# A change to a kernel

A Trainium2 kernel in raw Bass. Each change is traced through the code before it is run; then its result is given, and at the end why.

## The inputs

From the reference program:

~~~python
D_MODEL = 1024
BATCH = 1
SEQ = 256
DEPTH = 2
N_A_LAYERS = DEPTH // 2
N_B_LAYERS = DEPTH - N_A_LAYERS
HEAD_DIM = 64
RWKV_HEADS = D_MODEL // HEAD_DIM
DECAY_LORA = 64
AAA_LORA = 64
GATE_LORA = 160
ATTN_HEADS = D_MODEL // HEAD_DIM
KV_HEADS = 4
GROUP = ATTN_HEADS // KV_HEADS
WINDOW = 128
BLOCK = 128
D_FF = 2816
CONV_WIDTH = 3
RMS_EPS = 1e-6
GN_EPS = 64e-5
NEG_INF = -1e30
N_MIXERS = 2
CHUNK = 128
GMLP_WIDTH = 2 * D_MODEL
GMLP_GROUPS = 8
GMLP_GROUP_DIM = GMLP_WIDTH // GMLP_GROUPS
FOX_HEAD_DIM = 64
FOX_HEADS = D_MODEL // FOX_HEAD_DIM
FOX_WIDTH = FOX_HEADS * FOX_HEAD_DIM
Q_BLOCK = 128
D_FF_2 = 4 * D_MODEL
N_GMLP = (DEPTH + 1) // 2
N_FOX = DEPTH // 2
LN_EPS = 1e-5
_drawn_inputs = setup_inputs
def setup_inputs(seed=0):
    out = dict(first_inputs(seed))
    for name, value in second_inputs(seed + 1).items():
        if name != "x":
            out[name + "_2"] = value
    return out
def setup_inputs(seed=0):
    import zlib
    import numpy as np
    out = dict(_drawn_inputs(seed))
    spreads = {}
    factors = {'w_decay1': 8.0,
     'w_decay2': 8.0,
     'sinks': 5.565,
     'conv_b': 3.408,
     'gmlp_ln_g_2': 8.0,
     'gmlp_ln_b_2': 8.0,
     'fox_q_g_2': 30.947,
     'fox_k_g_2': 33.54,
     'mix_norm_g_2': 5.824,
     'mlp_norm_g_2': 3.805}
    for name, (base, spread) in spreads.items():
        noise = np.random.default_rng([zlib.crc32(name.encode()), seed]).standard_normal(out[name].shape)
        drawn = base * np.exp(spread * noise) if base else spread * noise
        out[name] = __import__('jax').numpy.asarray(drawn.astype(out[name].dtype))
    for name, factor in factors.items():
        out[name] = (out[name] * factor).astype(out[name].dtype)
    return out
~~~

## The kernel

This version passes the check below. Parts that the changes do not touch are left out, as marked.

~~~python
from contextlib import ExitStack
import concourse.bass as bass
from concourse import mybir
ACT = mybir.ActivationFunctionType
ALU = mybir.AluOpType
F32 = mybir.dt.float32
F32R = mybir.dt.float32r
AXX = mybir.AxisListType.X
P = 128
T = 256
NT = T // P
D = 1024
NF = D // P
H = 16
HD = 64
# ... lines 16 to 26 left out
S_R, S_K, S_A, S_W, S_H, S_X, S_MA, S_MB = 0, 2048, 4096, 6144, 8192, 10248, 12296, 14344
# ... lines 28 to 30 left out
AT_S, AT_PT, AT_ST = 12288, 13440, 14208
# ... lines 32 to 36 left out
    slots, at = [], {}
# ... lines 38 to 42 left out
        at[name] = len(slots)
# ... lines 44 to 84 left out
    phase("fo", [d(A["fox_w_out_2"][0], 256 * q) for q in range(4)])
    mlp(1)
    return slots, at
def core_stages():
    def order(text):
        return [(w[:-2], int(w[-2]), int(w[-1])) for w in text.split()]
    return order("""
# ... lines 92 to 99 stand in the diff
    slots, at = weight_stream(A)
    special = [n for n, s in enumerate(slots) if s[0] in ("L1A", "L1G", "L2", "G2", "KEPT")]
    def unit0(n):
        return 2 * (n - sum(s < n for s in special))
    unit_slot = [(n, j) for n in range(len(slots)) if n not in special for j in range(2)]
    stages = core_stages()
    stage_no = {s: k for k, s in enumerate(stages)}
    with ExitStack() as ctx:
        def sb(name, shape, dt=F32):
# ... lines 109 to 111 left out
        x_sb = sb("x_sb", [P, NT, D])
        xs = sb("xs", [P, NT, D])
        raw = sb("raw", [P, RAW, 2048])
        uhi = sb("uhi", [P, RING, 1024], F32R)
        ulo = sb("ulo", [P, RING, 1024], F32R)
        xn_hi = sb("xn_hi", [P, NF, T], F32R)
        xn_lo = sb("xn_lo", [P, NF, T], F32R)
        xm_hi = sb("xm_hi", [P, NF, T], F32R)
        xm_lo = sb("xm_lo", [P, NF, T], F32R)
        sc_ = sb("scratch", [P, SCRATCH])
        gb = sb("gb", [P, 3, D])
        vec = sb("vec", [P, 640])
        ident = sb("ident", [P, P])
        ones = sb("ones", [P, P])
        bones = sb("bones", [P, P])
        causal = sb("causal", [P, P])
        tm = sb("tm", [P, 6, HD])
        stat = sb("stat", [P, 48])
        epsc = sb("epsc", [P, 4])
        lh = sb("lh", [P, T])
        tg = sb("tg", [P, 2, T])
        sm = sb("sm", [P, 128])
        ps = ctx.enter_context(nc.psum_tensor("ps", [P, 4096], F32))
        def S(off, n=2048):
            return sc_[:, off:off + n]
        def bank(b, n=512, off=0):
            return ps[:, 512 * b + off:512 * b + off + n]
        def acc(tok, half=None, base=0):
            if half is None:
                return ps[:, 512 * base + 1024 * tok:512 * base + 1024 * tok + 1024]
            return bank(base + 2 * tok + half)
# ... lines 143 to 149 left out
        rep = xs[:, 0, 2 * T:2 * T + P]
# ... lines 151 to 157 left out
        fqs = stat[:, 40:41]
        YG = gb[:, 0:2, :]
# ... lines 160 to 162 left out
        def by_head(ap):
            return ap.rearrange("p (h i) -> p h i", i=HD)
        def by_pair(ap):
            return ap.rearrange("p (j u i) -> p j u i", u=2, i=HD)
# ... lines 167 to 170 left out
        def core_buf(g, name):
            r, c = core_at(g)
            return by_head(r[:, c + 512 * CORE_SLOT[name]:c + 512 * CORE_SLOT[name] + 512])
# ... lines 174 to 182 left out
        def ra_view(u, jt, c):
            v = sc_[64 * u:64 * u + 64, 0:16384].rearrange("p (a b) -> p a b", b=8192)
            return v[:, :, T * jt + c.start:T * jt + c.stop]
        def core_kept(n, g, name):
            if n:
                v = f3(S(S_K if name == "ArbT" else S_A))[:, 4 * g:4 * g + 4, 0:P]
                return v.rearrange("p j (u t) -> p j u t", t=HD)
# ... lines 190 to 196 stand in the diff
                   "ya": (("A4", "A4T"), ("A4I", "Y")), "xz": (("A8I", "Y"), ("Y", "A8I")),
                   "l": (("Xn", "AoT"), ("AoT", "Xn")), "lz": (("L", "LT"), ("LTI", "Z")), "z2": (("L2I", "Z1"),)}
# ... lines 199 to 219 stand in the diff
                ring_total[b] += 1
                ring_use[k].append(ring_total[b])
        head_cols = xs[:, 0, 0:T].rearrange("p (f c) -> p f c", c=32)
        head_rows = xs[:, 1, :].rearrange("p (f c) -> p f c", c=P)
        k_squares = gb[:, 0:2, :].rearrange("p g (f t) -> p (g f) t", t=T)
        def swa_kz(g, u):
            return S(W_KZ).rearrange("p (g u t) -> p g u t", u=2, t=T)[:, g, u, :]
# ... lines 227 to 285 left out
        core_ps = sem("core_ps")
        moved = [sem(f"moved{b}") for b in range(8)]
# ... lines 288 to 370 left out
        def split_hi(act, m, i=None):
# ... lines 372 to 378 left out
            nc.scalar.activation(ring_unit(uhi, m, n), raw_unit(n, j), ACT.Copy).then_inc(hi_done, 1)
# ... lines 380 to 394 left out
        def mm(o, l, r, start, stop):
            return nc.tensor.matmul(o, l, r, start=start, stop=stop, skip_group_check=True)
# ... lines 397 to 451 left out
        def _(sp):
            for n in range(NT):
                sp.dma_start(x_sb[:, n, :], A["x"][0][P * n:P * n + P, :]).then_inc(x_in[n], 16)
            def load(n, i=None):
# ... lines 456 to 458 left out
                if n >= RAW:
# ... lines 460 to 467 left out
                    if at["v"] <= o < at["v"] + 4:
                        for g in range(2):
                            k = stage_no[("z2", 1, g)]
                            for b, use in zip(ring_bank[k], ring_use[k]):
                                sp.wait_ge(moved[b], use)
                        late = (None, ("u", 2, 0), ("st", 2, 0), ("rs", 3, 1))[o - at["v"]]
                        if late is not None:
                            sp.wait_ge(core_ps, stage_no[late] + 1)
# ... lines 476 to 535 left out
        def _(pool):
            steps = [0]
            def step(ins):
                steps[0] += 1
                ins.then_inc(pool_step, 1)
                pool.wait_ge(pool_step, steps[0])
# ... lines 542 to 605 left out
            def row(dst, src, s):
                n = src.shape[-1]
                pool.dma_start(dst, src.to_broadcast([P, n])).then_inc(s, 16)
# ... lines 609 to 627 left out
            pool.dma_start(S(AT_SINK, H), A["sinks"][0:1, :].to_broadcast([P, H])).then_inc(aux_in, 16)
# ... lines 629 to 634 left out
            pool.dma_start(S(G_LG, 2048), A["gmlp_ln_g_2"][0:1, :].to_broadcast([P, 2048])).then_inc(aux_in, 16)
            pool.dma_start(S(G_LB, 2048), A["gmlp_ln_b_2"][0:1, :].to_broadcast([P, 2048])).then_inc(aux_in, 16)
# ... lines 637 to 664 left out
        def _(pe):
# ... lines 666 to 764 left out
            for tok in range(NT):
                for half in range(2):
                    mm(acc(tok, half), tg0[:, P * tok:P * tok + P], g2[:, 512 * half:512 * half + 512], True, False)
# ... lines 768 to 771 left out
            for tok in range(NT):
                for half in range(2):
                    i = 2 * tok + half
                    last = mm(acc(tok, half), tg1[32 * i:32 * i + 32, P * tok:P * tok + P],
# ... lines 776 to 779 left out
            def wait_moved(stage):
                k = stage_no[stage]
                for b, use in zip(ring_bank[k], ring_use[k]):
                    pe.wait_ge(moved[b], use)
            rt, kt_, bt, at_ = (f3(S(q)) for q in (S_R, S_K, S_A, S_H))
            def core(name, i, g):
                k = stage_no[(name, i, g)]
                for b, use in zip(ring_bank[k], ring_use[k]):
                    if use > 1:
                        pe.wait_ge(moved[b], use - 1)
                    elif b < 4:
                        pe.wait_ge(v_done, 2)
                o = [bank(b) for b in ring_bank[k]]
                halves = [slice(0, 64), slice(64, 128)]
# ... lines 794 to 796 left out
                if name == "bonus":
                    pe.wait_ge(v_done, 2)
                    rk = f3(S(S_W))
                    for tok in range(NT):
                        for f in range(NF):
                            last = mm(o[0][:, 16 * tok + 2 * f:16 * tok + 2 * f + 2], rk[:, f, P * tok:P * tok + P], rks[:, f, :],
                                      True, True)
                elif name in ("sb", "sk"):
                    for j in range(4):
# ... lines 806 to 813 stand in the diff
                    adt = core_buf(g, "AdT")
                    for e in range(8):
                        for h in range(2):
                            hh = halves[h]
                            last = mm(o[0][hh, HD * e:HD * e + HD], adt[hh, e, :], ident[hh, hh], True, True)
                            if e % 2:
                                c = HD * (e // 2)
                                last = mm(o[1][halves[1 - h], c:c + HD], adt[hh, e, :], ident[hh, hh], True, True)
                elif name in CORE_MM:
                    if name == "a2":
                        pe.wait_ge(moved[ring_bank[stage_no[("ad", i, g)]][0]], ring_use[stage_no[("ad", i, g)]][0])
                    if name in CORE_TI:
                        pe.wait_ge(ti_done, ti_stages.index((CORE_TI[name], i, g)) + 1)
                    for j in range(4):
                        for n, (l, r) in enumerate(CORE_MM[name]):
                            for u in range(2):
                                for h in range(2):
                                    e = 2 * j + u
                                    if name == "l":
                                        oo = o[n][halves[h], HD * e:HD * e + HD]
                                    else:
                                        oo = o[u][halves[h ^ u], 256 * n + HD * j:256 * n + HD * j + HD]
                                    last = mm(oo, core_buf(g, l)[halves[h], e, :], core_buf(g, r)[halves[h], e, :], True,
                                              True)
                elif name in ("rv", "yk"):
                    pe.wait_ge(vc_done, i + 1)
                    if name == "yk":
                        for b in (2 * i, 2 * i + 1):
# ... lines 842 to 852 stand in the diff
                            last = nc.tensor.transpose(o[q][:, P * j:P * j + P],
                                                       (bt, kt_)[g][:, 4 * q + j, P * i:P * i + P], ident[:, :])
                else:
                    n, hh, c = i // 2, halves[i % 2], slice(64 * i, 64 * i + 64)
                    if name in ("rs", "ys"):
                        wait_moved(("st", i - 1, g))
                        if name == "rs":
                            wait_moved(("rv", n, g))
                        else:
# ... lines 862 to 880 stand in the diff
                        if name == "y":
                            wait_moved(("sb", n, g))
                            pe.wait_ge(core_ps, stage_no[("ys", i, 1) if i else ("yk", n, 1)] + 1)
                        for j in range(4 * g, 4 * g + 4):
# ... lines 885 to 900 stand in the diff
                    pe.wait_ge(mixlo_done, 2)
                    pe.wait_ge(gate_done, 2)
                if k == 1:
                    pe.wait_ge(proj_done, 16)
                    head_sums(k_squares, 4)
                if k == NF - 1:
                    pe.wait_ge(ops_done, 1)
                    core(*stages[4])
                    core(*stages[5])
                if k == 3:
                    pe.wait_ge(krecip_done, 1)
                    spread(k_norm, 4, core_ps)
            d_gemm(pe, "v", xn_hi, xn_lo, before=before_v)
            for st in stages[6:]:
                core(*st)
                if st == ("u", 3, 1):
# ... lines 917 to 919 left out
            for b in range(4, 8):
                pe.wait_ge(moved[b], ring_total[b])
            m = unit0(at["o"])
            for tok in range(NT):
                t = slice(P * tok, P * tok + P)
# ... lines 925 to 928 left out
                for j in range(5):
# ... lines 930 to 934 left out
                    for half in range(2):
                        c = slice(512 * half, 512 * half + 512)
                        mm(acc(tok, half, 4), xn_hi[:, j, t], wh[:, c], j == 0, False)
                        mm(acc(tok, half, 4), xn_hi[:, j, t], wl[:, c], False, False)
                    for half in range(2):
                        c = slice(512 * half, 512 * half + 512)
# ... lines 941 to 1191 left out
        def _(act):
# ... lines 1193 to 1198 left out
            def step(ins):
                steps[0] += 1
                ins.then_inc(act_step, 1)
                act.wait_ge(act_step, steps[0])
# ... lines 1203 to 1209 left out
            def rms(n, tok):
                A_(xs[:, tok, :], x_sb[:, tok, :], ACT.Square, accum_out=stat[:, tok:tok + 1]).then_inc(sq_done, 1)
# ... lines 1212 to 1214 left out
            def out_rms(k, tok, base):
                n = NT * (NT * k + tok)
                s0, s1, s2 = (stat[:, c + tok:c + tok + 1] for c in (8, 28, 30))
                A_(S(1024 * tok, 512), acc(tok, 0, base), ACT.Square, scale=D ** -0.5, accum_out=s0).then_inc(hsq_done, 1)
# ... lines 1219 to 1224 left out
                A_(stat[:, 10 + tok:11 + tok], s2, ACT.Sqrt, bias=s1).then_inc(hrms_done, 1)
# ... lines 1226 to 1240 left out
            def split_x(s, e, g, dst=xn_hi):
                for b in range(4):
# ... lines 1243 to 1245 left out
                    for f in range(2):
                        src = bank(b, T, T * f)
                        sc = 1.0 if g is None else col(g + 2 * b + f)
                        A_(dst[:, 2 * b + f, :], src, ACT.Copy, scale=sc).then_inc(xhi_done, 1)
# ... lines 1250 to 1284 left out
            for f in range(NF):
# ... lines 1286 to 1288 left out
                A_(xn_hi[:, f, :], f3(S(S_W))[:, f, :], ACT.Copy).then_inc(rhi_done, 1)
# ... lines 1290 to 1292 left out
            A_(lh[64:128, :], bank(7, T)[64:128, :], ACT.Copy).then_inc(lora_done, 1)
            def mixhi(k, src, dst):
                act.wait_ge(mix_done, k)
                A_(dst[:, :, :], f3(S(src)), ACT.Copy).then_inc(mixhi_done, 1)
# ... lines 1297 to 1309 left out
            A_(lh[:, :], bank(5, T), ACT.Copy).then_inc(gpart_done, 1)
# ... lines 1311 to 1322 left out
            def gates():
                act.wait_ge(lo_done, unit0(at["kept"] - RAW) + 2)
                for tok in range(NT):
                    act.wait_ge(gate_ps, tok + 1)
                    A_(gate_kept[:, tok, :], acc(tok), ACT.Copy).then_inc(gate_done, 1)
# ... lines 1328 to 1339 left out
            for tok in range(NT):
                A_(bonus_kept[:, tok, :], acc(tok), ACT.Copy).then_inc(v_done, 1)
            def gn_square(n):
                A_(S(S_MA, 1024), acc(n), ACT.Square).then_inc(ysq_done, 1)
            def gn_root(n):
                act.wait_ge(yvar_done, n + 1)
                A_(stat[:, 32:48], stat[:, 16:32], ACT.Sqrt, bias=epsc[:, 1:2], scale=1.0 / HD).then_inc(ystd_done, 1)
            def gated_hi(tok):
                for b in range(2):
                    act.wait_ge(tr_done, 4 + 2 * tok + b + 1)
                    A_(xn_hi[:, 4 * b:4 * b + 4, P * tok:P * tok + P],
                       bank(2 * tok + b).rearrange("p (f t) -> p f t", t=P), ACT.Copy).then_inc(xhi_done, 2)
            core_act = {"a2": ("A2", "A2T"), "a4": ("A4", "A4T"), "xz": ("Xn", "Z")}
            for k, (name, i, g) in enumerate(stages):
                if name not in (*core_act, "ad", "y1", "l", "z2", "rv", "tok", "u", "bonus"):
                    continue
                act.wait_ge(core_ps, k + 1)
                if name == "bonus":
                    A_(sm[:, 16:48], bank(ring_bank[k][0], 32), ACT.Copy).then_inc(bon_done, 1)
                    act.sem_inc(moved[ring_bank[k][0]], 1)
                    continue
                for q, b in enumerate(ring_bank[k]):
                    o = bank(b)
                    if name == "ad":
                        if q:
                            continue
                        ins = A_(core_buf(g, "Ad"), by_head(o), ACT.Copy)
                    elif name in core_act:
                        ins = A_(core_two(g, core_act[name], q), two(b), ACT.Copy)
                    elif name == "l":
                        ins = A_(core_buf(g, ("L", "LT")[q]), by_head(o), ACT.Copy)
                    elif name == "y1":
                        ins = A_(core_buf(g, "Y").rearrange("p (j u) t -> p j u t", u=2)[:, :, q, :],
                                 by_head(o[:, 0:256]), ACT.Copy)
# ... lines 1374 to 1385 stand in the diff
                if (name, i, g) == ("l", 1, 1):
                    gn_root(0)
                if (name, i, g) == ("u", 2, 1):
                    upto(28)
            gated_hi(0)
            act.wait_ge(core_ps, len(stages))
            gn_square(1)
# ... lines 1393 to 1398 left out
            def conv_ffn(l):
                m0, HP0 = unit0(at[f"ffn{l}"]), l * NP1
                caf = [S(C_A, 512).rearrange("p (f t) -> p f t", t=T), S(C_B, 512).rearrange("p (f t) -> p f t", t=T)]
                def taps(q, i=None):
# ... lines 1403 to 1405 left out
                    for part in range(2):
                        for t in range(2):
                            k = part * 22 + 2 * q + t
                            w = vec[:, bass.ds(V_CW + (3 * l + 2) * 44 + k + c, 1)]
                            last = A_(caf[part][:, t, :], bank(4 + 2 * (q % 2) + part, T, T * t), ACT.Copy, scale=w)
# ... lines 1411 to 1418 left out
                def hid_hi(q, i=None):
# ... lines 1420 to 1423 left out
                    A_(hid(xm_hi, ffn_buf(q)), S(C_H, 512).rearrange("p (f t) -> p f t", t=T), ACT.Copy)\
# ... lines 1425 to 1453 left out
            for tok in range(NT):
# ... lines 1455 to 1457 left out
                A_(S(W_V + 256 * tok, 256), bank(4 + tok, 256, 256), ACT.Copy).then_inc(v_done, 1)
                act.sem_inc(proj_done, 1)
                proj_q[0] += 1
            def swa_keys():
                for b in range(2):
                    act.wait_ge(kt_ps, b + 1)
                    kz = S(W_KZ).rearrange("p (g u t) -> p g u t", u=2, t=T)
                    A_(kz[0:64, 2 * b:2 * b + 2, 0, :], f3(bank(b))[0:64], ACT.Copy).then_inc(kz_done, 1)
            proj("q", f3(S(W_Q)), scale=SCALE, between=swa_keys)
            warm(ACT.Exp)
            def attention(a, name, fox):
                N0, m0 = 16 * a, unit0(at[name])
                st = S(AT_ST, 160).rearrange("p (h k) -> p h k", k=10)
                def half_hi(s):
                    for b in range(2):
                        act.wait_ge(att_ot, 4 * a + 2 * s + b + 1)
                        f = 4 * s + 2 * b
                        A_(xn_hi[:, f:f + 2, :], f3(bank(2 * s + b)), ACT.Copy).then_inc(att_ohi, 1)
                for h in range(H):
# ... lines 1477 to 1481 left out
                    A_(pt[:, 128:384], pt[:, 128:384], ACT.Exp, bias=st[:, h, 3:4],
                       accum_out=st[:, h, 5:6]).then_inc(att_exp, 1)
# ... lines 1484 to 1498 left out
            for h in range(2):
                upto(m + 8 * h + 11)
                act.wait_ge(unit_done, m + 8 * h + 8)
                for tok in range(NT):
                    A_(vg[:, tok, 1024 * h:1024 * h + 1024], acc(tok, base=4 - 4 * h), ACT.Gelu_apprx_tanh,
                       accum_out=stat[:, 16 + 2 * tok + h:17 + 2 * tok + h]).then_inc(gv_done, 1)
# ... lines 1505 to 1507 left out
            for tok in range(NT):
                A_(S((C_A, G_U + 2048)[tok], 2048), vg[:, tok, :], ACT.Square, bias=stat[:, 20 + tok:21 + tok],
                   accum_out=stat[:, 22 + tok:23 + tok]).then_inc(gsq_done, 1)
                upto(mu_ + 5 + tok)
            act.wait_ge(gsq_done, 2)
            A_(stat[:, 24:26], stat[:, 22:24], ACT.Sqrt, bias=epsc[:, 2:3], scale=1.0 / 2048).then_inc(gstd_done, 1)
# ... lines 1514 to 1518 left out
            def gate_hi(q):
# ... lines 1520 to 1522 left out
                A_(hid(xm_hi, q % 3), S(C_H, 512).rearrange("p (f t) -> p f t", t=T), ACT.Copy).then_inc(hhi_done, 1)
# ... lines 1524 to 1563 left out
            def head_squares(m, base):
                act.wait_ge(unit_done, m + 8)
                for tok in range(NT):
                    A_(S(F_V + D * tok, D), acc(tok, base=base), ACT.Square).then_inc(fsq_done, 1)
# ... lines 1568 to 1602 left out
            for tok in range(NT):
                A_(S(F_G + D * tok, D), acc(tok, base=4), ACT.Sigmoid).then_inc(fgate_done, 1)
# ... lines 1605 to 1608 left out
            A_(S(F_V, D), acc(0), ACT.Copy).then_inc(v_done, 1)
# ... lines 1610 to 1614 left out
        def _(dve):
# ... lines 1616 to 1621 left out
            def step(ins):
                steps[0] += 1
                ins.then_inc(dve_step, 1)
                dve.wait_ge(dve_step, steps[0])
                return ins
            TT, TS, STT = nc.vector.tensor_tensor, nc.vector.tensor_scalar, nc.vector.scalar_tensor_tensor
# ... lines 1628 to 1635 left out
            def norm(n, nxt_units=None):
                for tok in range(NT):
                    dve.wait_ge(rms_done, NT * n + tok + 1)
                    step(nc.vector.reciprocal(stat[:, 4 + tok:5 + tok], stat[:, 2 + tok:3 + tok]))
                    for c in ((slice(0, D),), (slice(0, D // 2), slice(D // 2, D)))[tok]:
                        TS(xs[:, tok, c], x_sb[:, tok, c], stat[:, 4 + tok:5 + tok], None, ALU.mult).then_inc(xs_done, 1)
# ... lines 1642 to 1652 left out
            def out_norm(n, nxt_units, k, row, loads, base=0):
                dve.wait_ge(gb_in[row], 16 * loads)
                for tok, (s, v) in enumerate(((tok_ps, n), (unit_done, nxt_units))):
                    dve.wait_ge(s, v)
                    TT(xs[:, tok, 512:1024], acc(tok, 1, base), gb[:, row, 512:1024], ALU.mult).then_inc(hg_half, 1)
# ... lines 1658 to 1694 left out
            def mixlo(k, src, hi, lo):
                dve.wait_ge(mixhi_done, k)
                TT(lo[:, :, :], f3(S(src)), hi[:, :, :].bitcast(F32), ALU.subtract).then_inc(mixlo_done, 1)
# ... lines 1698 to 1741 left out
            TT(S(S_MA).rearrange("p (k t) -> p k t", t=HD), G4,
               sm[:, 48:80].unsqueeze(2).to_broadcast([P, 4 * NF, HD]), ALU.subtract).then_inc(dd_done, 1)
# ... lines 1744 to 1772 left out
            dve.wait_ge(core_ps, 4)
            for q in range(4):
                kk = f3(S(S_H))[:, 2 * q:2 * q + 2, :]
                TT(kk, kk, f3(bank(4 + q)), ALU.mult).then_inc(moved[4 + q], 1)
            upto(22)
            for q in range(4):
                dve.wait_ge(moved[4 + q], 1)
# ... lines 1780 to 1787 left out
            def b16(ap):
                return ap.unsqueeze(2).to_broadcast([P, H, HD])
            def center(n):
# ... lines 1791 to 1793 left out
                mean = stat[:, 16 + 16 * n:32 + 16 * n]
                step(nc.vector.tensor_reduce(mean, h16(v), AXX, ALU.add))
                step(TS(mean, mean, 1.0 / HD, None, ALU.mult))
                TT(h16(xs[:, n, :]), h16(v), b16(mean), ALU.subtract).then_inc(vc_done, 1)
# ... lines 1798 to 1801 left out
            def bonus_add(n):
                dve.wait_ge(gb_in[2], 16)
                TT(bonus_kept[:, n, :], bonus_kept[:, n, :], gb[:, 2, :], ALU.add).then_inc(gnb_done, 1)
# ... lines 1805 to 1807 left out
                step(TT(bonus_kept[:, n, :], bonus_kept[:, n, :], gate_kept[:, n, :], ALU.mult))
            def gain_gate(n):
                dve.wait_ge(gb_in[2], 32)
                step(TT(gate_kept[:, n, :], gate_kept[:, n, :], gb[:, 2, :], ALU.mult))
            def gn_sums(n):
                dve.wait_ge(ysq_done, n + 1)
                nc.vector.tensor_reduce(stat[:, 16:32], h16(S(S_MA, 1024)), AXX, ALU.add).then_inc(yvar_done, 1)
# ... lines 1815 to 1824 stand in the diff
                for c in (slice(0, D),) if n == 0 else (slice(0, D // 2), slice(D // 2, D)):
                    TT(YG[:, n, c], YG[:, n, c], bonus_kept[:, n, c], ALU.add).then_inc(y_done, 1)
            def gated_lo(tok):
                for b in range(2):
                    dve.wait_ge(xhi_done, 4 * tok + 2 * b + 2)
                    c = slice(P * tok, P * tok + P)
                    TT(xn_lo[:, 4 * b:4 * b + 4, c], bank(2 * tok + b).rearrange("p (f t) -> p f t", t=P),
                       xn_hi[:, 4 * b:4 * b + 4, c].bitcast(F32), ALU.subtract).then_inc(xlo_done, 2)
            def beside(stage):
# ... lines 1834 to 1836 left out
                elif stage == ("sb", 1, 1):
                    bonus_times(0)
                    bonus_times(1)
                elif name == "sk" and i == 1:
                    bonus_add(g)
                elif name == "ya" and i == 1:
                    bonus_gate(g)
                elif name == "st" and i == 1:
                    gain_gate(g)
                elif stage == ("rs", 2, 1):
                    gn_sums(0)
                elif stage == ("lz", 1, 1):
                    gn_scale(0)
                    gn_gain(0)
                elif stage == ("st", 2, 1):
                    gn_bonus(0)
                    upto(25)
                elif stage == ("rs", 3, 1):
                    upto(27)
            def heads8(mask):
                return tm[:, mask:mask + 1, :].to_broadcast([P, 4, HD])
            def half_heads(ap, u):
                return ap.rearrange("p (j u) t -> p j u t", u=2)[:, :, u, :]
            def eye(heads):
                return tm[:, 4:5, :].to_broadcast([P, heads, HD])
            for k, (name, i, g) in enumerate(stages):
                if name not in ("sb", "sk", "ad", "a2", "a4", "ya", "l", "lz", "rs", "st"):
                    continue
                o = [bank(b) for b in ring_bank[k]]
                if name == "ad":
                    dve.wait_ge(moved[ring_bank[k][0]], ring_use[k][0])
                    TT(half_heads(core_buf(g, "Y"), 0), half_heads(core_buf(g, "Ad"), 0), eye(4), ALU.add)
                    TT(half_heads(core_buf(g, "Y"), 1), by_head(o[1][:, 0:256]), eye(4), ALU.add)\
                        .then_inc(moved[ring_bank[k][1]], 1)
                    continue
                if name in ("a2", "a4", "l"):
                    for b, use in zip(ring_bank[k], ring_use[k]):
                        dve.wait_ge(moved[b], use)
                    dst, a = {"a2": ("A2I", "A2T"), "a4": ("A4I", "A4T"), "l": ("LTI", "LT")}[name]
                    TT(core_buf(g, dst), core_buf(g, a), eye(8), ALU.add).then_inc(ti_done, 1)
                    continue
                dve.wait_ge(core_ps, k + 1)
                if name in ("ya", "lz"):
                    names = {"ya": ("A8I", "Y"), "lz": ("L2I", "Z1")}[name]
                    for u in range(2):
                        TT(core_two(g, names, u), two(ring_bank[k][u]),
                           tm[:, 4:6, :].unsqueeze(2).to_broadcast([P, 2, 4, HD]), ALU.add)\
                            .then_inc(moved[ring_bank[k][u]], 1)
                    beside((name, i, g))
                    continue
                if name in ("sb", "sk"):
                    v = [o[u].rearrange("p (j k t) -> p j k t", k=2, t=HD) for u in range(2)]
                    if name == "sb":
# ... lines 1890 to 1892 left out
                    for u in range(2):
                        if name == "sk":
                            dst = core_keys()[:, g].rearrange("p (j u) k t -> p j u k t", u=2)[:, :, u]
                            ins = TT(dst, v[u], tm[:, 0:2, :].unsqueeze(1).to_broadcast([P, 4, 2, HD]), ALU.mult)
                        else:
                            TT(half_heads(core_buf(g, "AoT"), u), v[u][:, :, 1, :], heads8(3), ALU.mult)
                            ins = TT(core_kept(i, g, "ArbT")[:, :, u, :], v[u][:, :, 0, :], heads8(0), ALU.mult)
                        ins.then_inc(moved[ring_bank[k][u]], 1)
# ... lines 1901 to 1911 stand in the diff
                if name == "st":
                    js = slice(4 * g, 4 * g + 4)
                    scale = eS[:, js, i:i + 1].to_broadcast([P, 4, HD])
                    if i == 0:
                        ins = TT(S0[:, js], o8[:, js], scale, ALU.mult)
                    else:
                        step(TT(S0[:, js], o8[:, js], S0[:, js], ALU.add))
                        ins = TT(S0[:, js], S0[:, js], scale, ALU.mult)
                ins.then_inc(moved[ring_bank[k][0]], 1)
# ... lines 1921 to 1933 left out
            def conv_ffn(l):
                m0, HP0 = unit0(at[f"ffn{l}"]), l * NP1
                c_ = [S(C_A, 512).rearrange("p (f t) -> p f t", t=T), S(C_B, 512).rearrange("p (f t) -> p f t", t=T)]
                def taps(q, i=None):
                    k, c = (0, 0) if i is None else (2 * i, 4 * i)
                    for back in (1, 2):
                        for part in range(2):
                            dve.wait_ge(tap_mid if back == 1 else tap_one,
                                        2 * k + 2 * (HP0 + q) + 1 + part)
                            for t in range(2):
# ... lines 1944 to 1946 left out
                                last = STT(o, bank(4 + 2 * (q % 2) + part, T, T * t)[:, 0:T - back], w, o,
                                           ALU.mult, ALU.add)
# ... lines 1949 to 1993 left out
            def attention(a, name, fox):
                N0, m0 = 16 * a, unit0(at[name])
                st = S(AT_ST, 160).rearrange("p (h k) -> p h k", k=10)
# ... lines 1997 to 2019 left out
                for h in range(H + 2):
                    if h < H:
# ... lines 2022 to 2030 left out
                        if fox:
                            TS(st[:, h, 2:4], st[:, h, 0:2], -1.0, None, ALU.mult).then_inc(att_nm, 1)
# ... lines 2033 to 2072 left out
            TS(stat[:, 20:22], stat[:, 20:22], -1.0 / 2048, None, ALU.mult).then_inc(gvar_done, 1)
# ... lines 2074 to 2135 left out
            TT(S(F_V), xn_hi[:, :, :].bitcast(F32).rearrange("p f t -> p (f t)"),
               xn_lo[:, :, :].bitcast(F32).rearrange("p f t -> p (f t)"), ALU.add).then_inc(xsum_done, 1)
# ... lines 2138 to 2174 left out
            nc.vector.tensor_tensor_scan(S(F_CUM, T)[0:H, :], ones[0:H, 0:1].to_broadcast([H, T]), z, 0.0,
                                         ALU.mult, ALU.add).then_inc(cum_done, 1)
# ... lines 2177 to 2181 left out
            copy(S(F_V + D, D), acc(1)).then_inc(v_done, 1)
# ... lines 2183 to 2208 left out
~~~

## The check

Each version is built for the chip and then run in the instruction-level simulator with its race detector on. The run must end, and the outputs must be finite and agree with the reference within bounds. A version can fail by a data race, a semaphore race, a deadlock, NaN or inf, wrong values, a read of memory that it has not written, or a refusal by the build. The simulator fills memory that was never written with NaN and refuses most reads of bytes that still belong to an earlier tile.

## Change 1, to the kernel above

~~~diff
--- before.py
+++ after.py
@@ -92,8 +92,8 @@
         kn00 kn10 kn20 kn30 sb00 sb01
         ad00 ad01 bonus00 a200 a201 sk00 y100 a400 y101 a401 sk01 tok00 ya00 ya01 tok01
         rv00 xz00 rv01 xz01 l00 yk00 l01 yk01 lz00 lz01 z200 sb10 z201 sb11
-        u00 u01 ad10 ad11 sv00 st00 sv01 st01 a210 sk10 a211 rs10 rs11 y110 a410 sk11 y111 a411
-        u10 u11 y00 y01 ys10 ys11 tok10 ya10 tok11 ya11 sv10 st10 sv11 st11 rv10 xz10 rv11 xz11 y10 y11
+        sv00 u00 sv01 u01 ad10 ad11 st00 st01 a210 sk10 a211 rs10 rs11 y110 a410 sk11 y111 a411
+        sv10 u10 sv11 u11 y00 y01 ys10 ys11 tok10 ya10 tok11 ya11 st10 st11 rv10 xz10 rv11 xz11 y10 y11
         l10 yk10 l11 yk11 rs20 lz10 rs21 lz11 z210 ys20 z211 ys21
         sv20 u20 sv21 u21 st20 st21 y20 rs30 rs31 ys30 ys31 u30 u31 y21 y30 y31""")
 def build(nc, A, out):
@@ -190,7 +190,7 @@
             r = S(S_W + 512 * (g + 1), 512) if name == "TT" else                 raw[:, (at["v"] + 2 * g + 1) % RAW, 1536:2048]
             return r.rearrange("p (j u t) -> p j u t", u=2, t=HD)
         def core_u(n):
-            return S(S_X + 1024 * n, 1024)
+            return S(S_X + 1024 * n, 1024).rearrange("p (c j i) -> p c j i", c=2, i=HD)
         def core_tok(n, k):
             return S(S_X + 2048 + 2048 * n + 1024 * k, 1024)
         CORE_MM = {"a2": (("AdT", "Ad"), ("Ad", "AdT")), "y1": (("A2I", "Y"),), "a4": (("A2T", "A2"), ("A2", "A2T")),
@@ -199,21 +199,25 @@
         CORE_NEED = {"y1": ["ad"], "a4": ["a2"], "ya": ["y1", "a4"], "xz": ["ya"], "l": ["xz", "sb"],
                      "lz": ["l", "xz"], "z2": ["lz"], "rv": ["sk"], "yk": ["sk"]}
         CORE_TI = {"y1": "a2", "ya": "a4", "lz": "l"}
-        CORE_BANKS = {"rv": 1, "u": 1, "sv": 1, "bonus": 1, "kn": 1, "y": 0, "ys": 0, "yk": 0}
+        CORE_BANKS = {"rs": 1, "u": 1, "sv": 1, "bonus": 1, "kn": 1, "y": 0, "ys": 0, "yk": 0}
         ti_stages = [st for st in stages if st[0] in ("a2", "a4", "l")]
-        ring_bank, ring_use, ring_total = {}, {}, [0] * 8
+        ring_bank, ring_use, ring_total, held = {}, {}, [0] * 8, []
         ring_last = [-8, -7, -6, -5, -12, -11, -10, -9]
         for k, st in enumerate(stages):
             if st[0] == "st":
                 n = stage_no[("sv", st[1], st[2])]
                 ring_bank[k], ring_use[k] = ring_bank[n], ring_use[n]
+                held.remove(ring_bank[k][0])
                 continue
             free = range(8)
             if k < stage_no[("bonus", 0, 0)] or k > stage_no[("yk", 1, 0)]:
                 free = range(4, 8)
             elif k > stage_no[("yk", 0, 0)]:
                 free = range(2, 8)
+            free = [b for b in free if b not in held]
             ring_bank[k] = sorted(free, key=lambda b: ring_last[b])[0:CORE_BANKS.get(st[0], 2)]
+            if st[0] == "sv":
+                held.append(ring_bank[k][0])
             ring_use[k] = []
             for b in ring_bank[k]:
                 ring_last[b] = k
@@ -806,8 +810,9 @@
                         jt = 4 * g + j
                         for h in range(2):
                             for u in range(2):
-                                hh, c = (h + u) % 2, slice(128 * i + 64 * ((h + u) % 2), 128 * i + 64 * ((h + u) % 2) + 64)
-                                last = mm(o[u][halves[hh], 128 * j:128 * j + 128],
+                                hh = h if name == "sb" else (h + u) % 2
+                                c = slice(128 * i + 64 * hh, 128 * i + 64 * hh + 64)
+                                last = mm(o[u][halves[hh ^ u if name == "sb" else hh], 128 * j:128 * j + 128],
                                           (bt if name == "sb" else kt_)[halves[u], jt, c], ra_view(u, jt, c), True, True)
                 elif name == "ad":
                     pe.wait_ge(adt_done, 2 * i + g + 1)
@@ -842,11 +847,22 @@
                             pe.wait_ge(moved[b], ring_total[b])
                     for e in range(8):
                         head = 8 * g + e
-                        for hh in halves:
-                            oo = o[0][hh, HD * e:HD * e + HD] if name == "rv" else                                 bank(2 * i + e % 2)[hh, HD * (head // 2):HD * (head // 2) + HD]
+                        for h, hh in enumerate(halves):
+                            u = e % 2
+                            if name == "rv":
+                                oo = o[h][halves[h ^ u], HD * (e // 2):HD * (e // 2) + HD]
+                            else:
+                                oo = bank(2 * i + u)[halves[h ^ u], HD * (head // 2):HD * (head // 2) + HD]
                             last = mm(oo, core_keys()[hh, g, e, int(name == "rv"), :],
                                       xs[hh, i, HD * head:HD * head + HD], name == "rv" or head < 2,
                                       name == "rv")
+                elif name == "tok" and g == 0:
+                    for jt in range(NF):
+                        for h in range(2):
+                            for u in range(2):
+                                hu = halves[u]
+                                last = mm(o[u][halves[h ^ u], HD * jt:HD * jt + HD],
+                                          bt[hu, jt, P * i + 64 * h:P * i + 64 * h + 64], ident[hu, hu], True, True)
                 elif name == "tok":
                     for q in range(2):
                         for j in range(4):
@@ -862,19 +878,26 @@
                             pe.wait_ge(core_ps, stage_no[("yk", n, 1)] + 1)
                         for j in range(4 * g, 4 * g + 4):
                             for u in range(2):
-                                oo = o[u] if name == "rs" else bank(2 * n + u)
-                                last = mm(oo[hh, HD * j:HD * j + HD], (at_ if name == "rs" else rt)[halves[u], j, c],
+                                ho = halves[(i % 2) ^ u]
+                                if name == "rs":
+                                    oo = o[0][ho, HD * (j - 4 * g):HD * (j - 4 * g) + HD]
+                                else:
+                                    oo = bank(2 * n + u)[ho, HD * j:HD * j + HD]
+                                last = mm(oo, (at_ if name == "rs" else rt)[halves[u], j, c],
                                           S0[halves[u], j, :], name == "rs", name == "rs")
                     elif name == "u":
                         wait_moved(("z2", n, g))
                         wait_moved(("rs", i, g) if i else ("rv", n, g))
-                        for e in range(8):
-                            head = 8 * g + e
-                            last = mm(o[0][hh, HD * e:HD * e + HD], core_kept(n, g, "TT")[hh, e // 2, e % 2, :],
-                                      by_head(core_u(n))[hh, head, :], True, True)
+                        for j in range(4):
+                            for u in range(2):
+                                ho = halves[(i % 2) ^ u]
+                                last = mm(o[0][ho, HD * j:HD * j + HD], core_kept(n, g, "TT")[ho, j, u, :],
+                                          core_u(n)[ho, i % 2, 4 * g + j, :], True, True)
                     else:
                         if name != "sv":
                             wait_moved(("u", i, g))
+                            if name == "st":
+                                pe.wait_ge(core_ps, stage_no[("sv", i, g)] + 1)
                         else:
                             for q in range(2):
                                 wait_moved(("tok", n, q))
@@ -885,16 +908,17 @@
                             for u in range(2):
                                 head = 2 * j + u
                                 hc = slice(HD * head, HD * head + HD)
-                                V, U = xs[hh, n, hc], core_u(n)[hh, hc]
+                                ho = halves[(i % 2) ^ u]
+                                V, U = xs[hh, n, hc], core_u(n)[ho, i % 2, j, :]
                                 if name == "y":
-                                    oo = bank(2 * n + u)[hh, HD * j:HD * j + HD]
-                                    last = mm(oo, core_kept(n, j // 4, "ArbT")[hh, j % 4, u, :], U, False, True)
+                                    oo = bank(2 * n + u)[ho, HD * j:HD * j + HD]
+                                    last = mm(oo, core_kept(n, j // 4, "ArbT")[ho, j % 4, u, :], U, False, True)
                                 else:
                                     oo = o[0][halves[u], HD * j:HD * j + HD]
                                     if name == "sv":
                                         last = mm(oo, core_tok(n, 1)[hh, hc], V, j == 4 * g, False)
                                     else:
-                                        last = mm(oo, core_tok(n, 0)[hh, hc], U, False, True)
+                                        last = mm(oo, core_tok(n, 0)[ho, hc], U, False, True)
                 last.then_inc(core_ps, 1)
             def before_v(k):
                 if k == 0:
@@ -1374,12 +1398,13 @@
                     elif name == "z2":
                         ins = A_(core_kept(i, g, "TT")[:, :, q, :], by_head(o[:, 0:256]), ACT.Copy)
                     elif name == "rv":
-                        ins = A_(core_u(i)[:, 512 * g:512 * g + 512], o, ACT.Copy)
+                        ins = A_(core_u(i)[:, q, 4 * g:4 * g + 4, :], by_head(o[:, 0:256]), ACT.Copy)
+                    elif name == "tok" and g == 0:
+                        ins = A_(by_pair(core_tok(i, 0))[:, :, q, :], by_head(o), ACT.Copy)
                     elif name == "tok":
                         ins = A_(core_tok(i, g)[:, 512 * q:512 * q + 512], o, ACT.Copy)
                     else:
-                        hh = slice(64 * (i % 2), 64 * (i % 2) + 64)
-                        ins = A_(core_u(i // 2)[hh, 512 * g:512 * g + 512], o[hh, :], ACT.Copy)
+                        ins = A_(core_u(i // 2)[:, i % 2, 4 * g:4 * g + 4, :], by_head(o[:, 0:256]), ACT.Copy)
                     ins.then_inc(moved[b], 1)
                 if (name, i, g) == ("l", 1, 0):
                     gn_square(0)
@@ -1815,10 +1840,13 @@
             def gn_scale(n):
                 dve.wait_ge(ystd_done, n + 1)
                 step(nc.vector.reciprocal(stat[:, 16:32], stat[:, 32:48]))
-                step(TT(by_pair(YG[:, n, :]).rearrange("p j u i -> p u j i"),
-                        acc(n).rearrange("p (u j i) -> p u j i", u=2, i=HD),
-                        stat[:, 16:32].rearrange("p (u j) -> p u j", u=2).unsqueeze(3).to_broadcast([P, 2, 8, HD]),
-                        ALU.mult))
+                a = acc(n).rearrange("p (u j i) -> p u j i", u=2, i=HD)
+                root = stat[:, 16:32].rearrange("p (u j) -> p u j", u=2).unsqueeze(3).to_broadcast([P, 2, 8, HD])
+                TT(by_pair(YG[:, n, :])[:, :, 0, :], a[:, 0], root[:, 0], ALU.mult)
+                for q in range(2):
+                    ho, hi = slice(64 * q, 64 * q + 64), slice(64 - 64 * q, 128 - 64 * q)
+                    last = TT(by_pair(YG[:, n, :])[ho, :, 1, :], a[hi, 1], root[hi, 1], ALU.mult)
+                step(last)
             def gn_gain(n):
                 step(TT(YG[:, n, :], YG[:, n, :], gate_kept[:, n, :], ALU.mult))
             def gn_bonus(n):
@@ -1901,11 +1929,8 @@
                     beside((name, i, g))
                     continue
                 if name == "rs":
-                    hh = slice(64 * (i % 2), 64 * (i % 2) + 64)
-                    js = slice(4 * g, 4 * g + 4)
-                    for u in range(2):
-                        r = by_pair(core_u(i // 2))[hh, js, u, :]
-                        TT(r, r, by_head(o[u])[hh, js], ALU.add).then_inc(moved[ring_bank[k][u]], 1)
+                    r = core_u(i // 2)[:, i % 2, 4 * g:4 * g + 4, :]
+                    TT(r, r, by_head(o[0][:, 0:256]), ALU.add).then_inc(moved[ring_bank[k][0]], 1)
                     beside((name, i, g))
                     continue
                 o8 = by_head(o[0])
~~~

### Trace

1. Hunks in order.
- Stage order: `sv00`, `sv01` move ahead of `u00`, `u01`; `sv10`, `sv11` ahead of `u10`, `u11`; the `st` stages stay later.
- `core_u(n)`: now a view `p c j i`, shape [128, 2, 8, 64].
- `CORE_BANKS`: `rv` takes 2 banks, `rs` takes 1; a `held` list keeps an `sv` bank out of the ring until its `st`.
- PE `sb`: input half `h`, output half `h ^ u`.
- PE `rv`/`yk`: outputs at `halves[h ^ u]`; `rv` writes bank `o[h]`.
- PE `tok`, g == 0: 64×64 identity matmuls into `o[u][halves[h ^ u]]`.
- PE `rs`/`ys`/`u`/`y`/`st`: half `ho = halves[(i % 2) ^ u]`; `st` gains a wait on `core_ps`.
- ACT `rv`, `tok`, `u` copies: new views, all 128 partitions.
- DVE `gn_scale`: one `step(TT)` becomes three TTs.
- DVE `rs`: one TT, one `moved` increment.

2. Stage numbers and the ring. Lines one to three hold 6, 15 and 14 stages (0 to 34). New numbering: sv00=35, u00=36, sv01=37, u01=38, ad10=39, ad11=40, st00=41, st01=42; sv10=53, sv11=55, st10=65, st11=66. Can another stage take the `sv` bank while the group is open? `free = [b for b in free if b not in held]` excludes it for 36 to 40 and 54 to 64; `held.remove` runs at `st`. After `yk00` the ring has banks 2 to 7, so four remain with two held. After `yk10` it has 4 to 7: sv20, sv21 hold two, u20 and u21 need one each. No stage comes up short.

3. `moved` counts. `rv`: ACT loops `for q, b in enumerate(ring_bank[k])` and increments each of two banks once. `rs`: one bank, one `then_inc(moved[ring_bank[k][0]], 1)`. Both equal the `ring_total[b] += 1` per bank. `sv`/`st` share one use, incremented by DVE at `st`. The moved `sv` waits on `tok(n, 0..1)`: sv00 needs tok00, tok01 (earlier); sv10 at 53 has n = 1 // 2 = 0, the same stages. No wait points forward on PE.

4. Row tiles in one bank. The Trainium skill, page "PSUM — Partial Sum Buffer", states that two TensorE writes from different row tiles of one tiling mode into one bank × quadrant collide, and that a start flag clears bits for the whole bank on the quadrants written. For each (bank, output half), which row tile writes?
- `sb`: bank u, row tile u only.
- `rv`: bank h, row tile h only.
- `tok` g == 0: bank u, row tile u only.
- `rs`: one bank, output half (i%2)^u, row tile u; disjoint halves.
- `u`: operands and output all on `ho`.
- `yk`: bank 2n+u half h^u from row tile h. `ys(i)`: bank 2n+u, half (i%2)^u, row tile u. `y(i)`: same place, row tile `ho`. These are separated by the waits `core_ps ≥ yk(n,1)+1` and `≥ ys(i,1)+1`. At i = 0, y00 writes bank 0 half 0 and bank 1 half 1; the next PE stage ys10 writes bank 0 half 1 and bank 1 half 0, different quadrants.
- `sv` writes half u from row tile `hh`; `st` writes half u from row tile `ho`. For u = 1 these differ; the added `pe.wait_ge(core_ps, stage_no[("sv", i, g)] + 1)` orders them on completion.

5. Accumulation bits. `yk`: start when `head < 2`: head 0 starts bank 2i on halves 0 and 1 (h = 0, 1), head 1 bank 2i+1 on halves 1 and 0. Later heads use new columns with clear bits and overwrite. `sv`: start at j = 4g for each u, covering half u; later j overwrite, `st` adds. Sound.

6. Layout. Chunk c, head parity u lives on half c^u.
- `rv`: bank h, columns 64·(e//2) < 256; ACT copies to `core_u(i)[:, q, 4g:4g+4, :]`, [128,4,64] both sides. All 128 partitions × 256 columns were written (e = 0..7).
- `rs(i=1, g=1)`: j = 4..7 gives columns 0..255; DVE adds into `core_u(0)[:, 1, 4:8, :]`.
- `u` reads `TT[ho, j, u]`. `z2` writes `o[u][halves[h ^ u]]` and copies it to `[:, :, q, :]`. The chunk in buffer half h depends on `sb`: now input chunk h goes to output half h^u, so `AoT` and `ArbT` hold chunk c on half c^u. `l` multiplies `Xn` and `AoT` on the same half h, so `Xn` must agree; it derives from `AdT`, whose fill is in lines 1890 to 1892, left out. `L` keeps the half, `lz` and `z2` each flip odd heads, so `TT` ends on c^u, matching `ho`.
- `tok0` holds chunk h of head 2jt+u on half h^u, column pair slot u; `st` reads `[ho, hc]`. It matches.
- `sk` is unchanged, keys on half = chunk, matching `xs[hh]`.

7. Buffer order for `core_u`. The ACT copy of u(0,g) overwrites `[:, 0, 4g:4g+4]` after `core_ps`; DVE `rs` touches c = 1 after `rv` was moved (PE waited, DVE waits `core_ps`). Byte ranges differ by c and g, within the same 1024 columns as before.

8. `gn_scale`, operands. `acc(n)` is PSUM, `root` is `stat` in SBUF, output `YG` in SBUF. For q = 0 both inputs start at partition 64, output at partition 0, 64 partitions; q = 1 is the reverse. The Trainium skill, page "VectorE: DVE Perf Modes", restricts start partitions among SBUF inputs; there is one SBUF input and one PSUM input here, and its model tracks the output quadrant separately. Whether a 64-partition shift is accepted, the Trainium skill does not say outright. Values: bank 2n+1 holds chunk c on half c^1, the variance in `stat[:, 24:32]` was reduced on the same partitions, so `a[hi,1]` and `root[hi,1]` pair correctly and land on the token's half. `gn_sums` needs no centring by partition in the printed lines.

9. `gn_scale`, order. The three TTs write disjoint parts of `YG`: slot 0 on all partitions, slot 1 per half. Only the third carries `step`. `gn_gain` then reads all of `YG[:, n, :]`. Is the first TT's write covered? The PSUM page calls the VectorE queue strict FIFO, and the measured stale-read hazard concerns the directly preceding op, removed by a semaphore or one intervening op. The first TT has two intervening ops, the second has one, plus the wait on the third's completion. The reciprocal before them is still stepped. Closed by `step(last)`.

10. Neighbours. DVE `rs11` is followed by `sk11`, which touches other buffers. The new ACT `tok` copies write disjoint slots q. Held banks shift ring pressure, yet each reuse waits `moved[b] ≥ use − 1` from an earlier stage, whose ACT or DVE handler comes earlier in stage order; `beside` hooks are keyed to stages whose mutual order is unchanged.

11. Weighing. No certain fault was found. The riskiest new access is the partition-shifted TT in `gn_scale`, closed for order by `step(last)` and legal as far as the stated rule on SBUF inputs reaches; next is the `AdT` layout, whose fill is left out. The `sv`/`st` row-tile change is closed by the added `core_ps` wait. The forecast is a pass.

Verdict before the run: it passes the check (chance of passing: 72 in 100).

### Result

The version passed the check. It also gave the right result on a Trainium2 chip.

## Why change 1 passed

A near version failed with a data race:

~~~text
PsumBankConflict: PSUM bank conflict (core 0): PE WRITE(ps) and the earlier PE WRITE(ps) both use PSUM bank 5, partitions 64-95, and nothing orders them: the earlier instruction is PE instruction #1358 and engine PE is only synchronized with PE instructions through #1294. PSUM collision: two Tensor Engine matmuls from different row tiles (stationary operands at SBUF partitions 0 and 64, tiling mode 64x64) write the same PSUM bank quadrant (partitions 64-127 and 64-127) without ordering. The PE array runs different row tiles of one tiling mode concurrently; on trn2 this is NRT error 1004 (PSUM_COLLISION) at 4 or more fp32 columns per matmul and silently wrong sums at 1-2 columns.
[cut]
~~~

From that version to this one:

~~~diff
--- before.py
+++ after.py
@@ -93,6 +93,6 @@
         ad00 ad01 bonus00 a200 a201 sk00 y100 a400 y101 a401 sk01 tok00 ya00 ya01 tok01
         rv00 xz00 rv01 xz01 l00 yk00 l01 yk01 lz00 lz01 z200 sb10 z201 sb11
-        u00 u01 ad10 ad11 sv00 st00 sv01 st01 a210 sk10 a211 rs10 rs11 y110 a410 sk11 y111 a411
-        u10 u11 y00 y01 ys10 ys11 tok10 ya10 tok11 ya11 sv10 st10 sv11 st11 rv10 xz10 rv11 xz11 y10 y11
+        sv00 u00 sv01 u01 ad10 ad11 st00 st01 a210 sk10 a211 rs10 rs11 y110 a410 sk11 y111 a411
+        sv10 u10 sv11 u11 y00 y01 ys10 ys11 tok10 ya10 tok11 ya11 st10 st11 rv10 xz10 rv11 xz11 y10 y11
         l10 yk10 l11 yk11 rs20 lz10 rs21 lz11 z210 ys20 z211 ys21
         sv20 u20 sv21 u21 st20 st21 y20 rs30 rs31 ys30 ys31 u30 u31 y21 y30 y31""")
@@ -202,5 +202,5 @@
         CORE_BANKS = {"rs": 1, "u": 1, "sv": 1, "bonus": 1, "kn": 1, "y": 0, "ys": 0, "yk": 0}
         ti_stages = [st for st in stages if st[0] in ("a2", "a4", "l")]
-        ring_bank, ring_use, ring_total = {}, {}, [0] * 8
+        ring_bank, ring_use, ring_total, held = {}, {}, [0] * 8, []
         ring_last = [-8, -7, -6, -5, -12, -11, -10, -9]
         for k, st in enumerate(stages):
@@ -208,4 +208,5 @@
                 n = stage_no[("sv", st[1], st[2])]
                 ring_bank[k], ring_use[k] = ring_bank[n], ring_use[n]
+                held.remove(ring_bank[k][0])
                 continue
             free = range(8)
@@ -214,5 +215,8 @@
             elif k > stage_no[("yk", 0, 0)]:
                 free = range(2, 8)
+            free = [b for b in free if b not in held]
             ring_bank[k] = sorted(free, key=lambda b: ring_last[b])[0:CORE_BANKS.get(st[0], 2)]
+            if st[0] == "sv":
+                held.append(ring_bank[k][0])
             ring_use[k] = []
             for b in ring_bank[k]:
@@ -893,4 +897,6 @@
                         if name != "sv":
                             wait_moved(("u", i, g))
+                            if name == "st":
+                                pe.wait_ge(core_ps, stage_no[("sv", i, g)] + 1)
                         else:
                             for q in range(2):
~~~

The weak place is the group that `sv` opens and `st` closes in one bank. Both write `o[0][halves[u], ...]`, but `sv` loads `core_tok(n, 1)[hh, hc]` while `st` now loads `core_tok(n, 0)[ho, hc]`. For u = 1, `ho` is the other half. In the earlier kernel both used `hh`, one row tile, so queue order was enough.

The rule comes from the message and from the Trainium skill, page "PSUM — Partial Sum Buffer", which agree: matmuls from different row tiles of one tiling mode must be ordered before they share a bank quadrant.

The near version ran `sv00 st00` back to back. Its `wait_moved(("u", i, g))` covered a stage issued before `sv`. At i = 0, u = 1 the output is partitions 64-127, with stationary operands at 0 and 64, as in the message. That pair is likely the one named.

Two things now order it. `pe.wait_ge(core_ps, stage_no[("sv", i, g)] + 1)` waits for the last `sv` matmul. The new order also puts `sv` before `u`, so the wait on `u` covers it too. Neither was run alone.

`free = [b for b in free if b not in held]` keeps the open bank. Without it `ad11` would take the bank of `sv00` and wait on the later `st00` (not run).

The trace in hindsight. Step 4 decided it: it found the `sv`/`st` row-tile change and the added wait. It missed that the reorder also covers `sv` through `wait_moved(("u", i, g))`. Step 11 ranked this place third, behind `gn_scale` and `AdT`.

False: step 4, "the next PE stage ys10"; `y01` (58) follows `y00` (57), and `ys10` is 59. Step 10, "`rs11` is followed by `sk11`"; the next DVE stage is `a410` (49), before `sk11` (50).

Step 6 rested on the left-out `AdT` fill, and step 8 on an unstated rule for the partition-shifted TT. The pass and the right result on the chip settle both for this kernel.

To carry over. When a layout change moves the SBUF start partition of a matmul's operands, list the row tile of every writer of each PSUM bank quadrant, including the later matmuls of an open accumulation group. Where the tiles differ within one tiling mode, find a completion wait or an explicit drain that covers the earlier writer itself.
